# A change to a kernel

A Trainium2 kernel in Tile. Each change is traced through the code before it is run; then its result is given, and at the end why.

## The inputs

From the reference program:

~~~python
D_MODEL = 2048
BATCH = 1
SEQ = 512
DEPTH = 1
CTX_LEN = 256
GRID_W = 64
MIX_WIDTH = D_MODEL
POOL_WIDTH = 3 * MIX_WIDTH // 4
SSM_WIDTH = MIX_WIDTH - POOL_WIDTH
POOL_WINDOWS = (2, 4, 8, 16)
N_POOL_GROUPS = len(POOL_WINDOWS)
POOL_GROUP = POOL_WIDTH // N_POOL_GROUPS
SSM_GROUP = 16
N_SSM_GROUPS = SSM_WIDTH // SSM_GROUP
SSM_STATE = 64
D_FF = 5632
CONV_K = 3
DT_MIN, DT_MAX = 1e-3, 1e-1
EPS = 1e-6
kernel_name = "hybrid_pool_s5_prefix_dit_block"
_drawn_inputs = setup_inputs
def setup_inputs(seed: int = 0) -> dict:
    key = jax.random.key(seed)
    ks = jax.random.split(key, 26)
    f32 = jnp.float32
    nrm = lambda k, shape, s: jax.random.normal(k, shape, f32) * s
    G, P, H = N_SSM_GROUPS, SSM_STATE, SSM_GROUP
    a_im_base = jnp.pi * jnp.arange(P, dtype=f32)
    return {
        "x": nrm(ks[0], (BATCH, SEQ, D_MODEL), 1.0),
        "c": nrm(ks[1], (BATCH, D_MODEL), 1.0),
        "ctx": nrm(ks[2], (BATCH, CTX_LEN, D_MODEL), 1.0),
        "c_ctx": nrm(ks[3], (D_MODEL,), 1.0),
        "w_ada": nrm(ks[4], (DEPTH, D_MODEL, 6 * D_MODEL), 0.5 * D_MODEL ** -0.5),
        "b_ada": nrm(ks[5], (DEPTH, 6 * D_MODEL), 0.02),
        "w_in": nrm(ks[6], (DEPTH, D_MODEL, MIX_WIDTH), D_MODEL ** -0.5),
        "w_pool": nrm(ks[7], (DEPTH, N_POOL_GROUPS, POOL_GROUP, POOL_GROUP), POOL_GROUP ** -0.5),
        "pool_scale": 1.0 + nrm(ks[8], (DEPTH, POOL_WIDTH), 0.02),
        "ssm_a_re": -0.5 + nrm(ks[9], (DEPTH, 2, G, P), 0.01),
        "ssm_a_im": a_im_base + nrm(ks[10], (DEPTH, 2, G, P), 0.01),
        "ssm_log_dt": jax.random.uniform(ks[11], (DEPTH, 2, G), f32, math.log(DT_MIN), math.log(DT_MAX)),
        "ssm_b_re": nrm(ks[12], (DEPTH, 2, G, P, H), (2 * H) ** -0.5),
        "ssm_b_im": nrm(ks[13], (DEPTH, 2, G, P, H), (2 * H) ** -0.5),
        "ssm_c_re": nrm(ks[14], (DEPTH, 2, G, H, P), P ** -0.5),
        "ssm_c_im": nrm(ks[15], (DEPTH, 2, G, H, P), P ** -0.5),
        "ssm_d": nrm(ks[16], (DEPTH, SSM_WIDTH), 1.0),
        "w_glu": nrm(ks[17], (DEPTH, SSM_WIDTH, SSM_WIDTH), SSM_WIDTH ** -0.5),
        "w_out": nrm(ks[18], (DEPTH, MIX_WIDTH, D_MODEL), MIX_WIDTH ** -0.5),
        "g_pre_mix": 1.0 + nrm(ks[19], (DEPTH, D_MODEL), 0.02),
        "g_post_mix": 1.0 + nrm(ks[20], (DEPTH, D_MODEL), 0.02),
        "g_pre_ffn": 1.0 + nrm(ks[21], (DEPTH, D_MODEL), 0.02),
        "g_post_ffn": 1.0 + nrm(ks[22], (DEPTH, D_MODEL), 0.02),
        "w_up": nrm(ks[23], (DEPTH, D_MODEL, 2 * D_FF), D_MODEL ** -0.5),
        "w_conv": nrm(ks[24], (DEPTH, CONV_K, CONV_K, 2 * D_FF), 1.0 / CONV_K),
        "w_down": nrm(ks[25], (DEPTH, D_FF, D_MODEL), D_FF ** -0.5),
    }
def setup_inputs(seed=0):
    import zlib
    import numpy as np
    out = dict(_drawn_inputs(seed))
    spreads = {}
    factors = {'ctx': 64.0,
     'c_ctx': 64.0,
     'pool_scale': 8.0,
     'ssm_a_re': 64.0,
     'ssm_a_im': 43.272,
     'ssm_log_dt': 49.936,
     'ssm_b_re': 59.224,
     'ssm_b_im': 64.0,
     'ssm_c_re': 57.904,
     'ssm_c_im': 63.184,
     'g_pre_mix': 8.0,
     'g_post_mix': 8.0,
     'g_pre_ffn': 18.704,
     'g_post_ffn': 32.967}
    for name, (base, spread) in spreads.items():
        noise = np.random.default_rng([zlib.crc32(name.encode()), seed]).standard_normal(out[name].shape)
        drawn = base * np.exp(spread * noise) if base else spread * noise
        out[name] = __import__('jax').numpy.asarray(drawn.astype(out[name].dtype))
    for name, factor in factors.items():
        out[name] = (out[name] * factor).astype(out[name].dtype)
    return out
~~~

## The kernel

This version passes the check below. Parts that the changes do not touch are left out, as marked.

~~~python
import math
from contextlib import ExitStack
import numpy as np
import concourse.bass as bass
import concourse.tile as tile
from concourse import mybir
import concourse._compat as _compat
def _warn_once_fixed(msg, *args, **kwargs):
    pass
_compat.warn_once_per_call_stack = _warn_once_fixed
try:
    _compat.log.warn_once_per_call_stack = _warn_once_fixed
except Exception:
    pass
F32 = mybir.dt.float32
F32R = mybir.dt.float32r
BF = mybir.dt.bfloat16
I32 = mybir.dt.int32
AF = mybir.ActivationFunctionType
OP = mybir.AluOpType
D = 2048
KT = 16
NCTX = 256
NLAT = 512
G, P, H = 32, 64, 16
DFF = 5632
NP = DFF // 128
EPS = 1e-6
T = 8
NCH = 96
WINS = (2, 4, 8, 16)
GRP = 4
NGRP = NP // GRP
class Stream:
    def __init__(self, nc, pool, pages, ahead, dahead, bufs):
        self.nc, self.pool, self.pages, self.ahead, self.dahead = nc, pool, pages, ahead, dahead
        self.bufs = bufs
        self.raws, self.made, self.i = [], [], 0
    def load(self, upto):
        while len(self.raws) < min(upto, len(self.pages)):
            key, ap = self.pages[len(self.raws)]
            n = ap.shape[-1]
            if key[:2] == ("uh", 1):
                raw = self.big("rawb", F32)
            else:
                raw = self.pool.tile([128, 1024], F32, name="raw", tag="raw", bufs=self.bufs[0])
            self.nc.sync.dma_start(raw[:, :n], ap)
            self.raws.append(raw)
    def make(self, upto):
        nc = self.nc
        while len(self.made) < min(upto, len(self.pages)):
# ... lines 52 to 59 left out
            else:
                hi = self.pool.tile([128, 1024], F32R, name="whi", tag="whi", bufs=self.bufs[1])
                lo = self.pool.tile([128, 1024], F32R, name="wlo", tag="wlo", bufs=self.bufs[2])
            nc.scalar.activation(hi[:, :n], raw[:, :n], AF.Copy)
            nc.vector.tensor_tensor(lo[:, :n], raw[:, :n], hi[:, :n].bitcast(F32), op=OP.subtract)
            self.made.append((key, hi, lo))
    def get(self, key):
        self.make(self.i + 1 + self.ahead)
        k, hi, lo = self.made[self.i]
        assert k == key, (k, key)
        self.made[self.i] = None
        self.i += 1
        return hi, lo
class Threads:
    def __init__(self, share):
        self.th, self.page, self.share, self.debt = [], 0, share, 0.0
    def add(self, gen, prio=2):
        t = [gen, self.page, False, prio]
        self.th.append(t)
        self.th.sort(key=lambda u: u[3])
        return t
    def _step(self, t):
        try:
            c, lag = next(t[0])
            t[1] = self.page + lag
            return c
        except StopIteration:
            t[2] = True
            self.th.remove(t)
            return 0.0
    def tick(self, us=5.2):
        self.page += us / 5.2
        left = us * self.share - self.debt
        for t in list(self.th):
            while not t[2] and t[1] <= self.page and left > 0:
                left -= self._step(t)
        self.debt = max(0.0, -left)
    def drain(self):
        self.finish(*list(self.th))
    def finish(self, *ts):
        for t in ts:
            while not t[2]:
                self.page = max(self.page, t[1])
                self._step(t)
def emit(tc, A, out, xs_dram, dbg=None):
    nc = tc.nc
    V, S, PO, PE = nc.vector, nc.scalar, nc.gpsimd, nc.tensor
    es = ExitStack()
    es.enter_context(tc.manual_schedule())
    sb = es.enter_context(tc.tile_pool(name="sb", bufs=1))
    ps = es.enter_context(tc.tile_pool(name="ps", bufs=8, space=bass.MemoryType.PSUM))
    ring = es.enter_context(tc.tile_pool(name="ring", bufs=1))
    NPG = 28
    u_dram = nc.dram_tensor("u_scratch", (4, 128, 768), F32, kind="Internal").ap()
    e_dram = nc.dram_tensor("e_scratch", (8, 16, 960), F32, kind="Internal").ap()
    def dump(name, ap):
        if dbg is not None and name in dbg:
            nc.sync.dma_start(dbg[name], ap)
    def shaped(t, shape, parts=slice(0, 128)):
        n = 1
        for x in shape:
# ... lines 121 to 130 left out
    def pg(name, shape=(1024,), dt=F32, parts=128):
        return shaped(sb.tile([128, 1024], dt, name=name, tag="pg", bufs=NPG), shape, slice(0, parts))
    def bank(name, cols=512, parts=128):
        t = ps.tile([128, 512], F32, name=name, tag="bank")
        return t[:parts, :cols]
    def cst(name, shape, dt=F32):
        return sb.tile(shape, dt, name=name, tag=name)
    def gvload(ap, q=None):
        r = ring.tile([128, 1024], F32, name="gv", tag="gv", bufs=2)
        nc.sync.dma_start(r[:], ap)
        return r
    def mm3(o, ahi, alo, bhi, blo, start, stop):
        PE.matmul(o, ahi, bhi, start=start, stop=False)
        PE.matmul(o, ahi, blo, start=False, stop=False)
        PE.matmul(o, alo, bhi, start=False, stop=stop)
    pages = [(("ws", i), A["w_ssm"][i]) for i in range(8)]
    GLU = 3
    GO = (3, 2, 1, 0)
    BO = [3 * g + k for g in GO for k in range(3)]
# ... lines 150 to 159 left out
    NH = 2
# ... lines 161 to 175 left out
    W = Stream(nc, ring, pages, 1, 1, (2, 2, 2))
    W.big = lambda name, dt=F32R: sb.tile([128, 1024], dt, name=name, tag="pg", bufs=NPG)
    bg = Threads(0.76)
    phA = ExitStack()
    pa = phA.enter_context(tc.tile_pool(name="pa", bufs=1))
    ph0 = ExitStack()
    p0 = ph0.enter_context(tc.tile_pool(name="p0", bufs=1))
    colp = cst("colp", [128, 12, 16])
    nc.scalar.dma_start(colp[:], A["cols"])
    bcol, gcol, ccol = colp[:, 0:6, :], colp[:, 6:10, :], colp[:, 10:12, :]
    ssp = pg("ssp", (3, 32))
    nc.scalar.dma_start(ssp, A["ssm_s"])
    srow = pa.tile([128, 2048], F32, name="srow")
    xrow = p0.tile([128, 2048], F32, name="xrow")
    ident = cst("ident", [128, 128])
    nc.scalar.dma_start(ident[:], A["ident"])
    pscol = cst("pscol", [128, 12])
    rcnt = cst("rcnt", [128, 4, 16])
    hmask = cst("hmask", [128, 16])
    sbr = pg("sbr", (2, 32, 16))
    BBt = pa.tile([128, 1024], F32, name="bb")
    BB = BBt[:].rearrange("p (r g h) -> p r g h", r=2, g=32)
    PIOt = pa.tile([128, 1024], F32, name="pio")
    PINOUT = PIOt[:].rearrange("p (a s r g) -> p a s r g", a=2, s=8, r=2)
    PIN, POUT = PINOUT[:, 0], PINOUT[:, 1]
    L8 = cst("l8", [128, 4, 32])
    ones = cst("ones", [128, 128])
    V.memset(ones[:], 1.0)
    scr = cst("scr", [128, 1024], BF)
    scol = cst("scol", [128, 16, 2])
    S.activation(scol[:, :, 0], ccol[:, 0, :], AF.Silu)
    S.activation(scol[:, :, 1], ccol[:, 1, :], AF.Silu)
    b1 = cst("b1", [128, 16])
    V.tensor_scalar(b1[:], bcol[:, 1, :], 1.0, None, op0=OP.add)
    sm = p0.tile([128, 12, 32], F32, name="sm")
    smi = p0.tile([128, 32], I32, name="smi")
    tb = p0.tile([128, 32, 16], F32, name="tb")
    PWp = pg("pw", (9, 2, 32))
    def Z(i):
        return sm[:, i, :]
    def ptt(o, a, b, op):
        PO.tensor_tensor(o, a, b, op=op)
    def pts(o, a, s1, op0, s2=None, op1=None):
        if s2 is None:
            PO.tensor_scalar(o, a, s1, None, op0=op0)
        else:
            PO.tensor_scalar(o, a, s1, s2, op0=op0, op1=op1)
    def pround(o, a, scale):
        pts(o, a, scale, OP.mult)
        pts(o, o, 12582912.0, OP.add)
        pts(o, o, -12582912.0, OP.add)
    def paxpy(y, x, c, t):
        pts(t, x, c, OP.mult)
        ptt(y, y, t, OP.add)
    def exp_acc(o, x, t1, t2, t3, t4):
        pts(t2, x, -190.0, OP.max, 190.0, OP.min)
        pround(t1, t2, 1.4426950408889634)
        paxpy(t2, t1, -0.693359375, t4)
        paxpy(t2, t1, 2.12194440e-4, t4)
        cs = [1.0 / math.factorial(k) for k in range(8)]
# ... lines 236 to 245 left out
    are, aim, ldt = ssp[:, 0, :], ssp[:, 1, :], ssp[:, 2, :]
# ... lines 247 to 249 left out
    def discretise1():
        ptt(Z(8), are, are, OP.mult)
        ptt(Z(9), aim, aim, OP.mult)
        ptt(Z(9), Z(8), Z(9), OP.add)
        exp_acc(Z(0), ldt, Z(4), Z(5), Z(6), Z(7))
        ptt(Z(1), are, Z(0), OP.mult)
        exp_acc(Z(2), Z(1), Z(4), Z(5), Z(6), Z(7))
        ptt(Z(1), aim, Z(0), OP.mult)
        pround(Z(4), Z(1), 1.0 / (2 * math.pi))
        for c in (c1, c2, c3):
            paxpy(Z(1), Z(4), -c, Z(7))
        pts(Z(1), Z(1), 3.1415925, OP.min, -3.1415925, OP.max)
    def discretise2():
        S.activation(Z(5), Z(1), AF.Sin)
        S.activation(Z(6), Z(1), AF.Sin, scale=0.5)
        V.reciprocal(Z(8), Z(9))
    def discretise3():
        ptt(Z(6), Z(6), Z(6), OP.mult)
        pts(Z(6), Z(6), -2.0, OP.mult, 1.0, OP.add)
        PO.memset(PWp[:, 0, 0, :], 1.0)
        PO.memset(PWp[:, 0, 1, :], 0.0)
        lr, li = PWp[:, 1, 0, :], PWp[:, 1, 1, :]
        ptt(lr, Z(2), Z(6), OP.mult)
        ptt(li, Z(2), Z(5), OP.mult)
        pts(Z(4), lr, -1.0, OP.add)
        ptt(Z(0), Z(4), are, OP.mult)
        ptt(Z(1), li, aim, OP.mult)
        ptt(Z(0), Z(0), Z(1), OP.add)
        ptt(Z(1), li, are, OP.mult)
        ptt(Z(2), Z(4), aim, OP.mult)
        ptt(Z(1), Z(1), Z(2), OP.subtract)
        ptt(Z(0), Z(0), Z(8), OP.mult)
        ptt(Z(1), Z(1), Z(8), OP.mult)
        fr = Z(0).unsqueeze(2).to_broadcast([128, 32, 16])
        fi = Z(1).unsqueeze(2).to_broadcast([128, 32, 16])
        ptt(BB[:, 0], sbr[:, 0], fr, OP.mult)
        ptt(tb[:], sbr[:, 1], fi, OP.mult)
        ptt(BB[:, 0], BB[:, 0], tb[:], OP.subtract)
        ptt(BB[:, 1], sbr[:, 1], fr, OP.mult)
        ptt(tb[:], sbr[:, 0], fi, OP.mult)
        ptt(BB[:, 1], BB[:, 1], tb[:], OP.add)
        tw = tb[:].rearrange("p a b -> p (a b)")
        for e0, n, m in ((1, 1, 1), (1, 2, 2), (1, 4, 4)):
            b = PWp[:, m]
            br_ = b[:, 0, :].unsqueeze(1).to_broadcast([128, n, 32])
            bi_ = b[:, 1, :].unsqueeze(1).to_broadcast([128, n, 32])
            ar_, ai_ = PWp[:, e0:e0 + n, 0, :], PWp[:, e0:e0 + n, 1, :]
            orr, oi = PWp[:, e0 + m:e0 + m + n, 0, :], PWp[:, e0 + m:e0 + m + n, 1, :]
            t1 = tw[:, :n * 32].rearrange("p (a b) -> p a b", a=n)
            ptt(orr, ar_, br_, OP.mult)
            ptt(t1, ai_, bi_, OP.mult)
            ptt(orr, orr, t1, OP.subtract)
            ptt(oi, ar_, bi_, OP.mult)
            ptt(t1, ai_, br_, OP.mult)
            ptt(oi, oi, t1, OP.add)
    def discretise4():
        PO.tensor_copy(PIN[0:64], PWp[0:64, 0:8])
        PO.tensor_copy(PIN[64:128], PWp[64:128, 0:8][:, ::-1])
        PO.tensor_copy(POUT[0:64], PWp[0:64, 1:9])
        PO.tensor_copy(POUT[64:128], PWp[64:128, 1:9][:, ::-1])
        PO.tensor_copy(L8[:, 0, :], PWp[:, 8, 0, :])
        PO.tensor_copy(L8[:, 1, :], PWp[:, 8, 0, :])
        pts(L8[:, 2, :], PWp[:, 8, 1, :], -1.0, OP.mult)
        PO.tensor_copy(L8[:, 3, :], PWp[:, 8, 1, :])
    xl, xc = [None] * 8, [None] * 4
    ssl, ssc = bank("ssl"), bank("ssc", 256)
    sc_sh = cst("scsh", [128, 2, 2, 16])
    sacc = cst("sacc", [128, 2, 2, 16])
    hT = [None] * KT
    hc = [None] * 4
    def rstd_of(sumsq, v, r, t):
        V.tensor_scalar(v, sumsq, 1.0 / D, EPS, op0=OP.mult, op1=OP.add)
        S.activation(r, v, AF.Abs_reciprocal_sqrt)
        V.tensor_tensor(t, r, r, op=OP.mult)
        V.tensor_tensor(t, t, v, op=OP.mult)
        V.tensor_scalar(t, t, -0.5, 1.5, op0=OP.mult, op1=OP.add)
        V.tensor_tensor(r, r, t, op=OP.mult)
# ... lines 327 to 340 left out
    rounds = {}
    early = {}
    def at(r, f):
        rounds.setdefault(r, []).append(f)
    def pre(r, f):
        early.setdefault(r, []).append(f)
    ada = {}
    def ada_round(R):
        q, j = divmod(R, 8)
        if j == 0:
            ada[q] = bank(f"ada{q}", 512, 2)
        t = p0.tile([128, 2, 512], F32, name="adak", tag="adak", bufs=4)
        nc.sync.dma_start(t[:], A["ada_k"][q, j])
        n, hf = 4 * q + j // 2, j % 2
        if R % 2:
            r = gvload(A["ada_n"][0, n, hf])
        else:
            r = p0.tile([128, 1024], F32, name="gv0", tag="gv0", bufs=2)
            nc.sync.dma_start(r[:], A["ada_n"][0, n, hf])
        for k in range(2):
            PE.matmul(ada[q], scol[:, 2 * j + k, :], t[:, k, :], start=(j == 0 and k == 0), stop=(j == 7 and k == 1))
        for f in early.pop(R, []):
            f()
        cs = slice(hf * 1024, (hf + 1) * 1024)
        V.scalar_tensor_tensor(scr[:], r[:], 1.0, srow[:, cs], op0=OP.mult, op1=OP.mult,
                               accum_out=sacc[:, hf, 0, n:n + 1])
        V.scalar_tensor_tensor(scr[:], r[:], 1.0, xrow[:, cs], op0=OP.mult, op1=OP.mult,
                               accum_out=sacc[:, hf, 1, n:n + 1])
    def ada_row(q):
        row = p0.tile([2, 512], F32, name="adar", tag="adar", bufs=1)
        S.activation(row[:], ada[q], AF.Copy)
        ada[q] = row
    def ada_cols(q):
        row = ada[q]
        tp = bank(f"adat{q}", 8)
        for k in range(4):
            PE.transpose(tp[:, 2 * k:2 * k + 2], row[:, k * 128:(k + 1) * 128], ident[0:2, 0:2])
        sl = slice(4 * q, 4 * q + 4)
        tpv = tp.rearrange("p (k s) -> p s k", s=2)
        def bc(c):
            return c.unsqueeze(1).to_broadcast([128, 2, 4])
        V.tensor_tensor(sc_sh[:, 1, :, sl], sacc[:, 0, :, sl], sacc[:, 1, :, sl], op=OP.add)
        V.tensor_tensor(sc_sh[:, 1, :, sl], sc_sh[:, 1, :, sl], bc(bcol[:, 0, sl]), op=OP.add)
        V.tensor_tensor(sc_sh[:, 0, :, sl], tpv, bc(b1[:, sl]), op=OP.add)
        V.tensor_tensor(sc_sh[:, 0, :, sl], sc_sh[:, 0, :, sl], bc(gcol[:, 0, sl]), op=OP.mult)
    def h_mul(kt):
        x = xl[kt // 2][:, kt % 2, :]
        V.scalar_tensor_tensor(x, x, sc_sh[:, 0, 0, kt:kt + 1], rst[:, :512], op0=OP.mult, op1=OP.mult)
        h = pg(f"hT{kt}", (2, 512), F32R)
        hT[kt] = h
        S.activation(h[:, 0, :], x, AF.Identity, bias=sc_sh[:, 1, 0, kt:kt + 1])
    def h_lo(kt):
        x = xl[kt // 2][:, kt % 2, :]
        h = hT[kt]
        V.scalar_tensor_tensor(h[:, 1, :], x, sc_sh[:, 1, 0, kt:kt + 1], h[:, 0, :].bitcast(F32), op0=OP.add,
                               op1=OP.subtract)
    def hc_hi(q):
        hch, hcl = pg(f"hch{q}", (4, 256), F32R), pg(f"hcl{q}", (4, 256), F32R)
        hc[q] = (hch, hcl)
        for k in range(4):
            kt = 4 * q + k
            c = xc[q][:, k, :]
            S.activation(c, c, AF.Identity, scale=sc_sh[:, 0, 1, kt:kt + 1], bias=sc_sh[:, 1, 1, kt:kt + 1])
        S.activation(hch, xc[q], AF.Copy)
    def hc_lo(q):
        V.tensor_tensor(hc[q][1], xc[q], hc[q][0].bitcast(F32), op=OP.subtract)
    ul, uc2 = [None] * 4, [None] * 2
    wcur = {}
    def u_piece(q, j, gb, ctx):
# ... lines 410 to 420 left out
        for k in range(2):
# ... lines 422 to 427 left out
            mm3(o, whi[:, c], wlo[:, c], bh, bl, q == 0 and kk == 0 and not (ctx and gb % 2),
                q == 3 and kk == 3 and (not ctx or gb % 2 == 1))
    rst = p0.tile([128, 768], F32, name="rst")
    def rstd_x():
        rv, rt = pg("rv", (768,)), pg("rt", (768,))
        for sl, o in ((slice(0, 512), ssl), (slice(512, 768), ssc)):
            rstd_of(o, rv[:, sl], rst[:, sl], rt[:, sl])
        for q in range(4):
            PO.tensor_tensor(xc[q], xc[q], rst[:, 512:].unsqueeze(1).to_broadcast([128, 4, 256]), op=OP.mult)
    for q in range(4):
        b = 8 * (q + 1)
        at(b - 1, lambda q=q: ada_row(q))
        pre(b, lambda q=q: ada_cols(q))
        pre(b, lambda q=q: h_mul(4 * q))
        pre(b + 1, lambda q=q: (h_mul(4 * q + 1), hc_hi(q)))
        pre(b + 1, lambda q=q: h_lo(4 * q))
        pre(b + 2, lambda q=q: (h_mul(4 * q + 2), h_lo(4 * q + 1)))
        at(b + 3, lambda q=q: (h_mul(4 * q + 3), hc_lo(q)))
        at(b + 4, lambda q=q: h_lo(4 * q + 2))
        at(b + 5, lambda q=q: h_lo(4 * q + 3))
        ps_ = [(j, gb, c) for j in range(2) for c in (0, 1) for gb in range(4)]
        for n, (j, gb, c) in enumerate(ps_):
# ... lines 450 to 455 left out
        tv = t.rearrange("p (g s h) -> p g s h", g=n, s=8)
# ... lines 457 to 462 left out
        eng.tensor_tensor(o_i, o_i, tv, op=OP.add)
        yield cost, 0
    def mi_build(k, t, tmp):
        g0 = 4 * k
        m = t.rearrange("p (r g i h) -> p r g i h", r=2, g=4, i=8)
        for _ in cmul_build(m[:, 0], m[:, 1], BB[:, 0, g0:g0 + 4, :], BB[:, 1, g0:g0 + 4, :], PIN, g0, 4, PO, tmp):
            pass
        return m
    mis, mts = {}, {}
    NMT = 6
    def mt_half(k, r):
        if r == 0:
            mts[k] = pg(f"mt{k}", (2, 4, 128))
        tp = bank("mtp")
        for g in range(4):
            PE.transpose(tp[:, g * 128:(g + 1) * 128], mis[k][:, r, g].rearrange("p i h -> p (i h)"), ident[:])
        S.activation(mts[k][:, r], tp.rearrange("p (g c) -> p g c", g=4), AF.Copy)
    def cond_rows():
        dgs = pg("dgs")
        for n in range(8):
            o = bank("crow")
            for k in range(4):
                dg = dgs[:, (4 * n + k) % 8 * 128:(4 * n + k) % 8 * 128 + 128]
                kt = 4 * (n // 2) + k
                V.tensor_scalar(dg, ident[:], scol[:, kt, n % 2:n % 2 + 1], None, op0=OP.mult)
                PE.matmul(o[:, k * 128:(k + 1) * 128], ones[:], dg, start=True, stop=True)
            S.activation((srow, xrow)[n % 2][:, n // 2 * 512:n // 2 * 512 + 512], o, AF.Copy)
    for k in range(NMT):
        at(13 + 3 * k, lambda k=k: mis.update({k: mi_build(k, pg("mi"), tb[:].rearrange("p a b -> p (a b)"))}))
        for r in range(2):
            at(13 + 4 + 3 * k + r, lambda k=k, r=r: mt_half(k, r))
    at(4, rstd_x)
    at(5, discretise4)
    at(6, lambda: W.load(2))
    at(9, lambda: W.make(2))
    for i in range(8):
# ... lines 499 to 501 left out
    for n in range(12):
# ... lines 503 to 505 left out
        if n == 6:
            nc.sync.dma_start(sbr, A["ssm_b"])
        if n == 8:
            discretise2()
            discretise3()
        if n % 3 == 2:
            ada_round(n // 3)
    for t, k in ((pscol, "pool_scale"), (rcnt, "rcnt"), (hmask, "hmask")):
        nc.sync.dma_start(t[:], A[k])
    for R in range(4, max(rounds) + 1):
        if R < 32:
            ada_round(R)
        for f in early.pop(R, []) + rounds.get(R, []):
            f()
    W.dahead = 1
# ... lines 521 to 523 left out
    p1 = ph1.enter_context(tc.tile_pool(name="p1", bufs=1))
    phb = ExitStack()
    pb = phb.enter_context(tc.tile_pool(name="pb", bufs=1))
    B = pb.tile([128, NCH, 2, 32], F32, name="B")
    upad = p1.tile([128, 528], F32, name="up")
    V.memset(upad[:, 0:8], 0.0)
    V.memset(upad[:, 520:528], 0.0)
    UT, SN, YG = [None] * 4, [None] * 4, [None] * 4
    pcx = {}
    def front():
        def mi_next(k):
            if k < 8:
                cm = pb.tile([128, 512], F32, name="cm", tag="cm", bufs=1)
                mis[k] = mi_build(k, pb.tile([128, 1024], F32, name="mi", tag="mi", bufs=1)[:], cm[:])
        for gb in range(4):
            uc = pg(f"uc{gb}", (8, NCH))
            S.activation(uc[:, ::-1, 32:], ul[gb].rearrange("p (c i) -> p i c", i=8), AF.Copy)
            S.activation(uc[:, ::-1, 0:32], uc2[gb // 2][:, gb % 2 * 256:gb % 2 * 256 + 256].rearrange(
# ... lines 542 to 570 left out
                    S.activation(dst[64:128, 0:32][:, ::-1], bv[64:128, 0:32], AF.Copy)
                    S.activation(dst[64:128, 32:96][:, ::-1], bv[64:128, 32:96], AF.Copy)
                yield 0.0, 0.2
        for s in range(1, NCH):
            t1 = pb.tile([128, 2, 2, 32], F32, name="sct", tag="sct", bufs=2)
            PO.tensor_tensor(t1[:, 0], B[:, s - 1, ::-1], L8[:, 2:4], op=OP.mult)
            PO.tensor_tensor(t1[:, 1], B[:, s - 1], L8[:, 0:2], op=OP.mult)
            PO.tensor_tensor(B[:, s], B[:, s], t1[:, 0], op=OP.add)
            PO.tensor_tensor(B[:, s], B[:, s], t1[:, 1], op=OP.add)
        yield 0.0, 25
        for gb in range(4):
            t = pg(f"SN{gb}", (2, 8, 64))
            SN[gb] = t
            for r in range(2):
                src = B[:, 31:95, r, 8 * gb:8 * gb + 8].rearrange("p c g -> p g c")
                sg = 1.0 if r == 0 else -1.0
                S.activation(t[0:64, r], src[0:64], AF.Copy, scale=sg)
                S.activation(t[64:128, r], src[64:128][:, :, ::-1], AF.Copy, scale=sg)
# ... lines 589 to 591 left out
        pc = phc.enter_context(tc.tile_pool(name="pc", bufs=1))
        pcx["es"] = phc
        R = [pc.tile([128, 4, 15, 16], F32, name=f"R{r}") for r in range(2)]
        for r in range(2):
            PO.memset(R[r][0:64, :, 0:7, :], 0.0)
            PO.memset(R[r][64:128, :, 8:15, :], 0.0)
        yg0 = pc.tile([128, 1024], F32, name="yg")
        cls, Mis, ygs = {}, {}, {0: yg0}
        def y_unit(u):
            gb, hf = divmod(u, 2)
            if gb == 2 and hf == 0:
                ygs[1] = sb.tile([128, 1024], F32, name="yg2", tag="pg", bufs=NPG)
            pp = slice(64 * (gb % 2), 64 * (gb % 2) + 64)
            yg = shaped(ygs[gb // 2], (8, 8, 16), pp)
            YG[gb] = yg
            cl, mi = cls.pop(u)[0], Mis.pop(u)
            yb = bank("yb")[pp]
            for g in range(4):
                gg = 4 * hf + g
                o = yb[:, g * 128:(g + 1) * 128]
                PE.matmul(o, SN[gb][:, 0, gg, :], cl[0][:, g].rearrange("p s h -> p (s h)"), start=True, stop=False)
                PE.matmul(o, SN[gb][:, 1, gg, :], cl[1][:, g].rearrange("p s h -> p (s h)"), start=False, stop=False)
                PE.matmul(o, UT[gb][:, gg, 32:96], mi[:, g].rearrange("p j h -> p (j h)"), start=False, stop=True)
            S.activation(yg[:, :, 4 * hf:4 * hf + 4, :].rearrange("p j g h -> p g j h"),
                         yb.rearrange("p (g j h) -> p g j h", g=4, j=8), AF.Gelu_apprx_tanh)
# ... lines 617 to 629 left out
        def cl_build(u):
            g4 = slice(4 * u, 4 * u + 4)
            cu = pc.tile([128, 2, 4, 16], F32, name="cu", tag="cu", bufs=3)
            nc.sync.dma_start(cu[:], A["ssm_c"][:, :, g4, :])
            du = pc.tile([16, 4, 16], F32, name="du", tag="du", bufs=3)
            nc.sync.dma_start(du[:], A["ssm_d"][:, g4, :])
            PO.tensor_tensor(du[:], du[:], hmask[0:16].unsqueeze(1).to_broadcast([16, 4, 16]), op=OP.mult)
            cl = [pc.tile([128, 4, 8, 16], F32, name=f"cl{r}", tag=f"cl{r}", bufs=3)[:] for r in range(2)]
            cm = p1.tile([128, 528], F32, name="cm", tag="ps2", bufs=2)
            for _ in cmul_build(cl[0], cl[1], cu[:, 0], cu[:, 1], POUT, 4 * u, 4, PO, cm[:, :512]):
                pass
            cls[u] = (cl, cu, du)
        def window(u):
            cl, cu, _ = cls[u]
            for r in range(2):
                sg = 1.0 if r == 0 else -1.0
                S.activation(R[r][0:64, :, 8:15, :], cl[r][0:64, :, 0:7, :], AF.Copy, scale=sg)
                S.activation(R[r][64:128, :, 0:7, :], cl[r][64:128, :, 1:8, :], AF.Copy, scale=sg)
                S.activation(R[r][:, :, 7, :], cu[:, r], AF.Copy, scale=sg)
# ... lines 649 to 653 left out
        for u in range(9):
            if u > 0:
                mi = pc.tile([128, 4, 8, 16], F32, name="Mi", tag="Mi", bufs=2)
# ... lines 657 to 660 left out
            if u < 8:
                du = cls[u][2]
                E = pc.tile([16, 4, 15, 16], F32, name="E", tag="E", bufs=1)
# ... lines 664 to 688 left out
    def u_block(b):
        o = bank(f"ub{b}")
        for j in range(2):
            whi, wlo = W.get(("wp", 2 * b + j))
            for k in range(8):
                h = hT[8 * j + k]
                c = slice(k * 128, (k + 1) * 128)
                mm3(o, whi[:, c], wlo[:, c], h[:, 0, :], h[:, 1, :], j == 0 and k == 0, j == 1 and k == 7)
                if k % 2 == 1 and (j == 0 or k < 7):
                    bg.tick(1.3)
            if j == 0 and b == BO[-1]:
                bg.finish(*pb_t)
                phs[0] = bg.add(phsplit(GO[0]), 1)
        u = upad
        bg.finish(*pb_t[-1:])
        S.activation(u[:, 8:520], o, AF.Copy)
        t = bg.add(pool_block(b, u), 1)
        bg.tick(1.3)
        return t
    def pool_block(b, u):
# ... lines 709 to 713 left out
        while st < w:
            a = p1.tile([128, 528], F32, name="ps2", tag="ps2", bufs=2)
# ... lines 716 to 737 left out
    def phsplit(gi):
        for k in range(3):
            b = 3 * gi + k
            t = pg(f"ph{b}", (2, 512), F32R)
            phl[b] = t
            n = BO.index(b)
            src = pblk[n // 2][:, n % 2, :]
            S.activation(t[:, 0, :], src, AF.Copy)
            V.tensor_tensor(t[:, 1, :], src, t[:, 0, :].bitcast(F32), op=OP.subtract)
            yield 0.6, 0
# ... lines 748 to 760 left out
    def pool_evict(gi, os):
        for db in range(3):
            b = 3 * gi + db
            m = pg(f"mx{b}", (2, 512), F32R)
            mixT[b] = m
            S.activation(m[:, 0, :], os[db], AF.Copy, scale=pscol[:, b:b + 1])
            V.scalar_tensor_tensor(m[:, 1, :], os[db], pscol[:, b:b + 1], m[:, 0, :].bitcast(F32), op0=OP.mult,
                                   op1=OP.subtract)
            yield 0.65, 0
# ... lines 770 to 772 left out
    def gemv():
        todo = [(c, n, hf) for c in range(3) for n in range(16) for hf in range(2)]
        tiles = []
        for x in range(len(todo)):
            while len(tiles) < min(x + 2, len(todo)):
                c, nt, hf = todo[len(tiles)]
                tiles.append(gvload(A["ada_n"][1 + c, nt, hf]))
            c, nt, hf = todo[x]
            V.scalar_tensor_tensor(scr[:], tiles[x][:], 1.0, srow[:, hf * 1024:(hf + 1) * 1024], op0=OP.mult,
                                   op1=OP.mult, accum_out=gacc[:, hf, c, nt:nt + 1])
            tiles[x] = None
            gv_state[0] = x + 1
            if nt == 15 and hf == 1:
                gfin(c)
            yield 1.8, 0
    def gfin(c):
        a = acol[:, c, :]
        V.tensor_tensor(a, gacc[:, 0, c, :], gacc[:, 1, c, :], op=OP.add)
        V.tensor_tensor(a, a, bcol[:, 2 + c, :], op=OP.add)
        if c in (0, 3):
            V.tensor_tensor(a, a, gcol[:, 1 if c == 0 else 3, :], op=OP.mult)
        elif c == 2:
            V.tensor_scalar(a, a, 1.0, None, op0=OP.add)
            V.tensor_tensor(a, a, gcol[:, 2, :], op=OP.mult)
# ... lines 797 to 819 left out
    def glu():
        os = [bank(f"glu{cb}") for cb in range(4)]
        for j in range(2):
            whi, wlo = W.get(("wg", j))
            for cb in range(4):
                for k in range(2):
                    c = slice(k * 512 + cb * 128, k * 512 + cb * 128 + 128)
                    y = yTr[2 * j + k]
                    mm3(os[cb], whi[:, c], wlo[:, c], y[:, 0, :], y[:, 1, :], j == 0 and k == 0, j == 1 and k == 1)
            bg.tick()
        bg.add(glu_evict(os), 0)
    def glu_evict(os):
        for cb in range(4):
            s = p1.tile([128, 528], F32, name="sg", tag="ps2", bufs=2)
            S.activation(s[:, :512], os[cb], AF.Sigmoid)
            V.tensor_tensor(s[:, :512], s[:, :512], yT[cb // 2][:, cb % 2, :], op=OP.mult)
            m = pg(f"mx{12 + cb}", (2, 512), F32R)
            mixT[12 + cb] = m
            S.activation(m[:, 0, :], s[:, :512], AF.Copy)
            V.tensor_tensor(m[:, 1, :], s[:, :512], m[:, 0, :].bitcast(F32), op=OP.subtract)
            yield 1.2, 0
    def rows_of(c, r, pool, tag, bufs):
        dgs = pool.tile([128, 1024], F32, name="dg", tag=tag, bufs=bufs)
        for q in range(4):
            o = bank("rowb")
            for k in range(4):
                dg = dgs[:, ((4 * q + k) % 8) * 128:((4 * q + k) % 8 + 1) * 128]
                V.tensor_scalar(dg, ident[:], acol[:, c, 4 * q + k:4 * q + k + 1], None, op0=OP.mult)
            yield 1.0, 0.3
            for k in range(4):
                dg = dgs[:, ((4 * q + k) % 8) * 128:((4 * q + k) % 8 + 1) * 128]
                PE.matmul(o[:, k * 128:(k + 1) * 128], ones[:], dg, start=True, stop=True)
            S.activation(r[q // 2][:, q % 2, :], o, AF.Copy)
    P3 = {}
    def second_half():
        bg.finish(fr_t)
        pcx["es"].close()
        P3["es"] = ExitStack()
        P3["p"] = p3 = P3["es"].enter_context(tc.tile_pool(name="p3", bufs=1))
        P3["arow"] = [p3.tile([128, 2, 512], F32, name=f"arow{j}")[:] for j in range(2)]
        while gv_state[0] < 32:
            bg._step(gv_t)
        glu()
        P3["ar_t"] = bg.add(rows_of(0, P3["arow"], p3, "dg", 1), 0)
        def loads():
            yield 0.0, 2
            for t in range(2):
                for j in range(2):
                    load_xin(t, j)
                    yield 0.0, 1
# ... lines 870 to 872 left out
    def rows_rstd(a, c, n):
        V.tensor_reduce(a[:, :, 12], a[:, :, c:c + n], op=OP.add, axis=mybir.AxisListType.X)
        rstd_of(a[:, :, 12], a[:, :, 13], a[:, :, 14], a[:, :, 15])
        return [a[:, k, 14:15] for k in range(a.shape[1])]
    def gate_piece(acc, row, t, d, o, eng):
        m = acc[t][d // 2][:, d % 2, :]
        V.tensor_tensor(m, m, o, op=OP.add)
        S.activation(scr[:, :512], m, AF.Square, accum_out=st8[:, t, d:d + 1])
        yield 0.65, 0
        eng.tensor_tensor(m, m, row[d // 2][:, d % 2, :], op=OP.mult)
        yield 0.65 if eng is V else 0.0, 0
    xin = {}
    def load_xin(t, j):
        xin[t, j] = P3["p"].tile([128, 1024], F32, name="xin", tag="xin", bufs=4)
        nc.sync.dma_start(xin[t, j][:], A["x_nat"][t, :, j * 1024:(j + 1) * 1024])
    def block_end(rep, d, os):
        bg.finish(P3["ar_t"])
        for t in range(2):
            yield from gate_piece(macc, P3["arow"], 2 * rep + t, d, os[t], V if d == 3 or (rep == 1 and d >= 3) else PO)
    def flat(a):
        return a.rearrange("p a b -> p (a b)")
    def norm_pair(rep):
# ... lines 895 to 926 left out
        cs = slice(rep * 256, rep * 256 + 256)
        for kk in range(8):
# ... lines 929 to 937 left out
            f = P3["p"].tile([128, 2, 256], F32, name="hf", tag="hf", bufs=3)
# ... lines 939 to 953 left out
    phs = {}
    for b in BO:
        pb_t.append(u_block(b))
    for n in range(4):
        if n < 3:
            bg.finish(*pb_t[3 * n:3 * n + 6])
            phs[n + 1] = bg.add(phsplit(GO[n + 1]), 1)
# ... lines 961 to 991 left out
        cs = slice(tp_ * 256, tp_ * 256 + 256)
# ... lines 993 to 1012 left out
    p2 = ph2.enter_context(tc.tile_pool(name="p2", bufs=1))
    wconv = p2.tile([128, 88, 9], F32, name="wconv")
    nc.scalar.dma_start(wconv[:], A["w_conv"])
    zp = [[p2.tile([128, 10, 66], F32, name=f"zp{j}{s}") for s in range(2)] for j in range(2)]
# ... lines 1017 to 1021 left out
    def gemv5():
        for hf in range(2):
            sr = p2.tile([128, 1024], F32, name="srow2", tag="srow2", bufs=1)
            nc.sync.dma_start(sr[:], A["c_row"][:, hf * 1024:(hf + 1) * 1024])
            S.activation(sr[:], sr[:], AF.Silu)
            for nt in range(16):
                r = gvload(A["ada_n"][4, nt, hf])
                yield 0.0, 1
                V.scalar_tensor_tensor(scr[:], r[:], 1.0, sr[:], op0=OP.mult, op1=OP.mult,
                                       accum_out=gacc[:, hf, 3, nt:nt + 1])
                yield 1.2, 0
        gfin(3)
        yield from rows_of(3, frow, p2, "srow2", 1)
    facc = [[None, None] for _ in range(4)]
    def conv(i):
        res = []
        for j in range(2):
            z = zp[j][i % 2]
            a = p2.tile([128, 8, 64], F32, name=f"cv{j}", tag=f"cv{j}", bufs=2)
# ... lines 1041 to 1056 left out
        gtl = p2.tile([128, 2, 512], F32R, name="g", tag="g", bufs=8)
# ... lines 1058 to 1084 left out
    def evict(gi, d, os):
        for t in range(4):
            f = facc[t][d // 2][:, d % 2, :]
            if gi == NGRP - 1:
                yield from gate_piece(facc, frow, t, d, os[t], PO)
            elif gi == 0:
                S.activation(f, os[t], AF.Copy)
                yield 0.0, 0
            else:
                V.tensor_tensor(f, f, os[t], op=OP.add)
                yield 0.65, 0
# ... lines 1096 to 1133 left out
    def x1_load(n):
        t, j = divmod(n, 2)
        if n < 4:
            x = p2.tile([128, 2, 512], F32R, name="g", tag="g", bufs=8)
            x = x[:].rearrange("p a b -> p (a b)").bitcast(F32)
        else:
            x = pg(f"x1_{t}{j}")
        nc.sync.dma_start(x, xs_dram[t, :, j * 1024:(j + 1) * 1024])
        xin[t, j] = x
    dfw = {}
    def finish_rows(t, r):
        w = 1024 if t < 3 else 512
        for j in range(2):
            f = facc[t][j].rearrange("p a b -> p (a b)")
            for c in range(0, 1024, w):
                fc = f[:, c:c + w]
                if j == 0 or c > 0:
                    V.scalar_tensor_tensor(fc, fc, r, xin[t, j][:, c:c + w], op0=OP.mult, op1=OP.add)
                else:
                    S.activation(fc, fc, AF.Copy, scale=r)
                    PO.tensor_tensor(fc, fc, xin[t, j][:, c:c + w], op=OP.add)
                nc.sync.dma_start(out[t, :, j * 1024 + c:j * 1024 + c + w], fc)
# ... lines 1156 to 1186 left out
def layout(inp):
    def a(n):
        return np.asarray(inp[n])
    def cc(x):
        return np.ascontiguousarray(x)
    def kpage(w, n0, n1, kts):
        K = w.shape[0]
        s = w[:, n0:n1].reshape(K // (128 * kts), kts, 128, n1 - n0)
        return s.transpose(0, 2, 1, 3).reshape(-1, 128, kts * (n1 - n0))
# ... lines 1196 to 1207 left out
    r["w_out2"] = cc(np.stack([kpage(wo[1536:], d * 512, d * 512 + 512, 2) for d in range(4)]))
    r["w_glu"] = cc(kpage(a("w_glu")[0], 0, 512, 2))
    wu = a("w_up")[0].reshape(2, 8, 128, 2, NP, 128)
    r["w_up"] = cc(wu.transpose(4, 3, 0, 2, 1, 5).reshape(NP, 4, 128, 1024))
    wd = a("w_down")[0].reshape(NGRP, GRP // 2, 2, 128, 4, 512)
    r["w_down"] = cc(wd.transpose(0, 4, 1, 3, 2, 5).reshape(NGRP, 4, GRP // 2, 128, 1024))
    wa = a("w_ada")[0]
    r["ada_k"] = cc(np.stack([kpage(wa, 2048 + q * 512, 2048 + q * 512 + 512, 2) for q in range(4)])
                    .reshape(4, 8, 128, 2, 512))
    n = [wa[:, c * 2048:(c + 1) * 2048].T.reshape(16, 128, 2, 1024).transpose(0, 2, 1, 3) for c in (0, 2, 3, 4, 5)]
    r["ada_n"] = cc(np.stack(n))
    def col(v):
        return v.reshape(-1, 128).T
    ba = a("b_ada")[0]
    cols = [col(ba[c * 2048:(c + 1) * 2048]) for c in range(6)]
# ... lines 1223 to 1236 left out
    r["hmask"] = cc(np.tile(np.eye(16, dtype=np.float32), (8, 1)))
# ... lines 1238 to 1247 left out
def kernel(**inputs):
# ... lines 1249 to 1252 left out
    A = {k: nc.dram_tensor("in_" + k, v.shape, mybir.dt.from_np(v.dtype), kind="ExternalInput").ap()
         for k, v in arrays.items()}
    o = nc.dram_tensor("out", (4, 128, D), F32, kind="ExternalOutput").ap()
    xs = nc.dram_tensor("x1_scratch", (4, 128, D), F32, kind="Internal").ap()
# ... lines 1257 to 1261 left out
~~~

## The check

Each version is built for the chip and then run in the instruction-level simulator with its race detector on. The run must end, and the outputs must be finite and agree with the reference within bounds. A version can fail by a data race, a semaphore race, a deadlock, NaN or inf, wrong values, a read of memory that it has not written, or a refusal by the build. The simulator fills memory that was never written with NaN and refuses most reads of bytes that still belong to an earlier tile. Tile gives a tile its slot at its first write; tiles of one tag take their slots in the order in which the code first writes them, while other ready work may be reordered; a deadlock over slots is found when the kernel is built.

## Change 1, to the kernel above

~~~diff
--- before.py
+++ after.py
@@ -186,7 +186,6 @@
     ssp = pg("ssp", (3, 32))
     nc.scalar.dma_start(ssp, A["ssm_s"])
     srow = pa.tile([128, 2048], F32, name="srow")
-    xrow = p0.tile([128, 2048], F32, name="xrow")
     ident = cst("ident", [128, 128])
     nc.scalar.dma_start(ident[:], A["ident"])
     pscol = cst("pscol", [128, 12])
@@ -198,13 +197,20 @@
     PIOt = pa.tile([128, 1024], F32, name="pio")
     PINOUT = PIOt[:].rearrange("p (a s r g) -> p a s r g", a=2, s=8, r=2)
     PIN, POUT = PINOUT[:, 0], PINOUT[:, 1]
-    L8 = cst("l8", [128, 4, 32])
+    L16 = cst("l16", [128, 4, 32])
+    lpt = pa.tile([128, 1024], F32, name="lp4")
+    lp = {"4": lpt[:].rearrange("p (k r g) -> p k r g", k=8, r=4)}
     ones = cst("ones", [128, 128])
     V.memset(ones[:], 1.0)
     scr = cst("scr", [128, 1024], BF)
-    scol = cst("scol", [128, 16, 2])
+    scol = p0.tile([128, 16, 32], F32, name="scol")
+    V.memset(scol[:], 0.0)
     S.activation(scol[:, :, 0], ccol[:, 0, :], AF.Silu)
     S.activation(scol[:, :, 1], ccol[:, 1, :], AF.Silu)
+    sel = cst("sel", [128, 2])
+    V.tensor_tensor(sel[:], ident[:, 0:2], ident[:, 32:34], op=OP.add)
+    V.tensor_tensor(sel[:], sel[:], ident[:, 64:66], op=OP.add)
+    V.tensor_tensor(sel[:], sel[:], ident[:, 96:98], op=OP.add)
     b1 = cst("b1", [128, 16])
     V.tensor_scalar(b1[:], bcol[:, 1, :], 1.0, None, op0=OP.add)
     sm = p0.tile([128, 12, 32], F32, name="sm")
@@ -307,14 +313,30 @@
         PO.tensor_copy(PIN[64:128], PWp[64:128, 0:8][:, ::-1])
         PO.tensor_copy(POUT[0:64], PWp[0:64, 1:9])
         PO.tensor_copy(POUT[64:128], PWp[64:128, 1:9][:, ::-1])
-        PO.tensor_copy(L8[:, 0, :], PWp[:, 8, 0, :])
-        PO.tensor_copy(L8[:, 1, :], PWp[:, 8, 0, :])
-        pts(L8[:, 2, :], PWp[:, 8, 1, :], -1.0, OP.mult)
-        PO.tensor_copy(L8[:, 3, :], PWp[:, 8, 1, :])
+        lw = pg("lw", (10, 2, 32))
+        PO.tensor_copy(lw[:, 1], PWp[:, 8])
+        tw = tb[:].rearrange("p a b -> p (a b)")
+        for e0, o0, n, m in ((1, 2, 1, 1), (1, 3, 2, 2), (1, 5, 4, 4), (8, 9, 1, 8)):
+            br_ = lw[:, m, 0, :].unsqueeze(1).to_broadcast([128, n, 32])
+            bi_ = lw[:, m, 1, :].unsqueeze(1).to_broadcast([128, n, 32])
+            ar_, ai_ = lw[:, e0:e0 + n, 0, :], lw[:, e0:e0 + n, 1, :]
+            orr, oi = lw[:, o0:o0 + n, 0, :], lw[:, o0:o0 + n, 1, :]
+            t1 = tw[:, :n * 32].rearrange("p (a b) -> p a b", a=n)
+            ptt(orr, ar_, br_, OP.mult)
+            ptt(t1, ai_, bi_, OP.mult)
+            ptt(orr, orr, t1, OP.subtract)
+            ptt(oi, ar_, bi_, OP.mult)
+            ptt(t1, ai_, br_, OP.mult)
+            ptt(oi, oi, t1, OP.add)
+        l4 = lp["4"]
+        for o, i in ((l4, slice(1, 9)), (L16[:].unsqueeze(1), slice(9, 10))):
+            PO.tensor_copy(o[:, :, 0], lw[:, i, 0])
+            PO.tensor_copy(o[:, :, 1], lw[:, i, 0])
+            pts(o[:, :, 2], lw[:, i, 1], -1.0, OP.mult)
+            PO.tensor_copy(o[:, :, 3], lw[:, i, 1])
     xl, xc = [None] * 8, [None] * 4
     ssl, ssc = bank("ssl"), bank("ssc", 256)
     sc_sh = cst("scsh", [128, 2, 2, 16])
-    sacc = cst("sacc", [128, 2, 2, 16])
     hT = [None] * KT
     hc = [None] * 4
     def rstd_of(sumsq, v, r, t):
@@ -346,43 +368,33 @@
         early.setdefault(r, []).append(f)
     ada = {}
     def ada_round(R):
-        q, j = divmod(R, 8)
+        q, w, j = R // 8, R // 4 % 2, R % 4
         if j == 0:
-            ada[q] = bank(f"ada{q}", 512, 2)
-        t = p0.tile([128, 2, 512], F32, name="adak", tag="adak", bufs=4)
-        nc.sync.dma_start(t[:], A["ada_k"][q, j])
-        n, hf = 4 * q + j // 2, j % 2
-        if R % 2:
-            r = gvload(A["ada_n"][0, n, hf])
-        else:
-            r = p0.tile([128, 1024], F32, name="gv0", tag="gv0", bufs=2)
-            nc.sync.dma_start(r[:], A["ada_n"][0, n, hf])
-        for k in range(2):
-            PE.matmul(ada[q], scol[:, 2 * j + k, :], t[:, k, :], start=(j == 0 and k == 0), stop=(j == 7 and k == 1))
+            ada[q, w] = bank(f"ada{q}{w}")
+        t = p0.tile([128, 4, 512], F32, name="adak", tag="adak", bufs=3)
+        nc.sync.dma_start(t[:], A["ada_k"][q, w, j])
+        for g in range(4):
+            PE.matmul(ada[q, w][32 * g:32 * g + 32, :], scol[:, 4 * j + g, :], t[:, g, :], start=j == 0, stop=j == 3)
         for f in early.pop(R, []):
             f()
-        cs = slice(hf * 1024, (hf + 1) * 1024)
-        V.scalar_tensor_tensor(scr[:], r[:], 1.0, srow[:, cs], op0=OP.mult, op1=OP.mult,
-                               accum_out=sacc[:, hf, 0, n:n + 1])
-        V.scalar_tensor_tensor(scr[:], r[:], 1.0, xrow[:, cs], op0=OP.mult, op1=OP.mult,
-                               accum_out=sacc[:, hf, 1, n:n + 1])
-    def ada_row(q):
-        row = p0.tile([2, 512], F32, name="adar", tag="adar", bufs=1)
-        S.activation(row[:], ada[q], AF.Copy)
-        ada[q] = row
-    def ada_cols(q):
-        row = ada[q]
+    def ada_row(q, w):
+        row = p0.tile([128, 512], F32, name="adar", tag="adar", bufs=2)
+        S.activation(row[:], ada[q, w], AF.Copy)
+        ada[q, w] = row
+    def ada_cols(q, w):
+        row = ada.pop((q, w))
         tp = bank(f"adat{q}", 8)
         for k in range(4):
-            PE.transpose(tp[:, 2 * k:2 * k + 2], row[:, k * 128:(k + 1) * 128], ident[0:2, 0:2])
+            PE.matmul(tp[:, 2 * k:2 * k + 2], row[:, k * 128:(k + 1) * 128], sel[:], start=True, stop=True)
         sl = slice(4 * q, 4 * q + 4)
         tpv = tp.rearrange("p (k s) -> p s k", s=2)
         def bc(c):
             return c.unsqueeze(1).to_broadcast([128, 2, 4])
-        V.tensor_tensor(sc_sh[:, 1, :, sl], sacc[:, 0, :, sl], sacc[:, 1, :, sl], op=OP.add)
-        V.tensor_tensor(sc_sh[:, 1, :, sl], sc_sh[:, 1, :, sl], bc(bcol[:, 0, sl]), op=OP.add)
-        V.tensor_tensor(sc_sh[:, 0, :, sl], tpv, bc(b1[:, sl]), op=OP.add)
-        V.tensor_tensor(sc_sh[:, 0, :, sl], sc_sh[:, 0, :, sl], bc(gcol[:, 0, sl]), op=OP.mult)
+        if w == 0:
+            V.tensor_tensor(sc_sh[:, 0, :, sl], tpv, bc(b1[:, sl]), op=OP.add)
+            V.tensor_tensor(sc_sh[:, 0, :, sl], sc_sh[:, 0, :, sl], bc(gcol[:, 0, sl]), op=OP.mult)
+        else:
+            V.tensor_tensor(sc_sh[:, 1, :, sl], tpv, bc(bcol[:, 0, sl]), op=OP.add)
     def h_mul(kt):
         x = xl[kt // 2][:, kt % 2, :]
         V.scalar_tensor_tensor(x, x, sc_sh[:, 0, 0, kt:kt + 1], rst[:, :512], op0=OP.mult, op1=OP.mult)
@@ -433,11 +445,13 @@
         for sl, o in ((slice(0, 512), ssl), (slice(512, 768), ssc)):
             rstd_of(o, rv[:, sl], rst[:, sl], rt[:, sl])
         for q in range(4):
-            PO.tensor_tensor(xc[q], xc[q], rst[:, 512:].unsqueeze(1).to_broadcast([128, 4, 256]), op=OP.mult)
+            V.tensor_tensor(xc[q], xc[q], rst[:, 512:].unsqueeze(1).to_broadcast([128, 4, 256]), op=OP.mult)
     for q in range(4):
         b = 8 * (q + 1)
-        at(b - 1, lambda q=q: ada_row(q))
-        pre(b, lambda q=q: ada_cols(q))
+        at(b - 5, lambda q=q: ada_row(q, 0))
+        pre(b - 3, lambda q=q: ada_cols(q, 0))
+        at(b - 1, lambda q=q: ada_row(q, 1))
+        pre(b, lambda q=q: ada_cols(q, 1))
         pre(b, lambda q=q: h_mul(4 * q))
         pre(b + 1, lambda q=q: (h_mul(4 * q + 1), hc_hi(q)))
         pre(b + 1, lambda q=q: h_lo(4 * q))
@@ -479,14 +493,13 @@
         S.activation(mts[k][:, r], tp.rearrange("p (g c) -> p g c", g=4), AF.Copy)
     def cond_rows():
         dgs = pg("dgs")
-        for n in range(8):
+        for n in range(4):
             o = bank("crow")
             for k in range(4):
                 dg = dgs[:, (4 * n + k) % 8 * 128:(4 * n + k) % 8 * 128 + 128]
-                kt = 4 * (n // 2) + k
-                V.tensor_scalar(dg, ident[:], scol[:, kt, n % 2:n % 2 + 1], None, op0=OP.mult)
+                V.tensor_scalar(dg, ident[:], scol[:, 4 * n + k, 0:1], None, op0=OP.mult)
                 PE.matmul(o[:, k * 128:(k + 1) * 128], ones[:], dg, start=True, stop=True)
-            S.activation((srow, xrow)[n % 2][:, n // 2 * 512:n // 2 * 512 + 512], o, AF.Copy)
+            S.activation(srow[:, n * 512:n * 512 + 512], o, AF.Copy)
     for k in range(NMT):
         at(13 + 3 * k, lambda k=k: mis.update({k: mi_build(k, pg("mi"), tb[:].rearrange("p a b -> p (a b)"))}))
         for r in range(2):
@@ -510,6 +523,8 @@
             discretise3()
         if n % 3 == 2:
             ada_round(n // 3)
+            for f in rounds.get(n // 3, []):
+                f()
     for t, k in ((pscol, "pool_scale"), (rcnt, "rcnt"), (hmask, "hmask")):
         nc.sync.dma_start(t[:], A[k])
     for R in range(4, max(rounds) + 1):
@@ -529,7 +544,7 @@
     V.memset(upad[:, 0:8], 0.0)
     V.memset(upad[:, 520:528], 0.0)
     UT, SN, YG = [None] * 4, [None] * 4, [None] * 4
-    pcx = {}
+    pcx, ub_done = {}, []
     def front():
         def mi_next(k):
             if k < 8:
@@ -571,13 +586,27 @@
                     S.activation(dst[64:128, 0:32][:, ::-1], bv[64:128, 0:32], AF.Copy)
                     S.activation(dst[64:128, 32:96][:, ::-1], bv[64:128, 32:96], AF.Copy)
                 yield 0.0, 0.2
-        for s in range(1, NCH):
-            t1 = pb.tile([128, 2, 2, 32], F32, name="sct", tag="sct", bufs=2)
-            PO.tensor_tensor(t1[:, 0], B[:, s - 1, ::-1], L8[:, 2:4], op=OP.mult)
-            PO.tensor_tensor(t1[:, 1], B[:, s - 1], L8[:, 0:2], op=OP.mult)
-            PO.tensor_tensor(B[:, s], B[:, s], t1[:, 0], op=OP.add)
-            PO.tensor_tensor(B[:, s], B[:, s], t1[:, 1], op=OP.add)
-        yield 0.0, 25
+        l4 = lp["4"]
+        def cma(x, y, p, n):
+            for r, sl in ((slice(None, None, -1), slice(2, 4)), (slice(None), slice(0, 2))):
+                t = pb.tile([128, 512], F32, name="sct", tag="cm", bufs=1)
+                tv = t[:, :n * 64].rearrange("p (n r g) -> p n r g", n=n, r=2)
+                V.tensor_tensor(tv, y[:, :, r], p[:, sl].unsqueeze(1).to_broadcast([128, n, 2, 32]), op=OP.mult)
+                V.tensor_tensor(x, x, tv, op=OP.add)
+            return 0.26 + n * 0.27
+        for c0 in (0, 16):
+            yield cma(B[:, c0 + 1:c0 + 16:2], B[:, c0:c0 + 15:2], l4[:, 0], 8), 0
+        for w, n, p in ((2, 8, l4[:, 1]), (4, 4, l4[:, 3]), (8, 2, l4[:, 7]), (16, 1, L16[:])):
+            yield cma(B[:, 2 * w - 1:32:2 * w], B[:, w - 1:31:2 * w], p, n), 0
+        yield cma(B[:, 32:33], B[:, 31:32], l4[:, 0], 1), 0
+        for m in range(1, 8):
+            yield cma(B[:, 32 + m:96:8], B[:, 31 + m:95:8], l4[:, 0], 8), 0
+        for s in range(1, 7):
+            yield cma(B[:, 39 + 8 * s:40 + 8 * s], B[:, 31 + 8 * s:32 + 8 * s], l4[:, 7], 1), 0
+        for m in range(7):
+            yield cma(B[:, 40 + m:96:8], B[:, 39:95:8], l4[:, m], 7), 0
+        while not ub_done:
+            yield 0.0, 1
         for gb in range(4):
             t = pg(f"SN{gb}", (2, 8, 64))
             SN[gb] = t
@@ -595,8 +624,7 @@
         for r in range(2):
             PO.memset(R[r][0:64, :, 0:7, :], 0.0)
             PO.memset(R[r][64:128, :, 8:15, :], 0.0)
-        yg0 = pc.tile([128, 1024], F32, name="yg")
-        cls, Mis, ygs = {}, {}, {0: yg0}
+        cls, Mis, ygs = {}, {}, {0: lpt}
         def y_unit(u):
             gb, hf = divmod(u, 2)
             if gb == 2 and hf == 0:
@@ -776,7 +804,7 @@
         for x in range(len(todo)):
             while len(tiles) < min(x + 2, len(todo)):
                 c, nt, hf = todo[len(tiles)]
-                tiles.append(gvload(A["ada_n"][1 + c, nt, hf]))
+                tiles.append(gvload(A["ada_n"][c, nt, hf]))
             c, nt, hf = todo[x]
             V.scalar_tensor_tensor(scr[:], tiles[x][:], 1.0, srow[:, hf * 1024:(hf + 1) * 1024], op0=OP.mult,
                                    op1=OP.mult, accum_out=gacc[:, hf, c, nt:nt + 1])
@@ -856,7 +884,7 @@
         pcx["es"].close()
         P3["es"] = ExitStack()
         P3["p"] = p3 = P3["es"].enter_context(tc.tile_pool(name="p3", bufs=1))
-        P3["arow"] = [p3.tile([128, 2, 512], F32, name=f"arow{j}")[:] for j in range(2)]
+        P3["arow"] = [t[:].rearrange("p (a b) -> p a b", a=2) for t in (BBt, PIOt)]
         while gv_state[0] < 32:
             bg._step(gv_t)
         glu()
@@ -954,6 +982,7 @@
     phs = {}
     for b in BO:
         pb_t.append(u_block(b))
+    ub_done.append(True)
     for n in range(4):
         if n < 3:
             bg.finish(*pb_t[3 * n:3 * n + 6])
@@ -1025,7 +1054,7 @@
             nc.sync.dma_start(sr[:], A["c_row"][:, hf * 1024:(hf + 1) * 1024])
             S.activation(sr[:], sr[:], AF.Silu)
             for nt in range(16):
-                r = gvload(A["ada_n"][4, nt, hf])
+                r = gvload(A["ada_n"][3, nt, hf])
                 yield 0.0, 1
                 V.scalar_tensor_tensor(scr[:], r[:], 1.0, sr[:], op0=OP.mult, op1=OP.mult,
                                        accum_out=gacc[:, hf, 3, nt:nt + 1])
@@ -1212,9 +1241,9 @@
     wd = a("w_down")[0].reshape(NGRP, GRP // 2, 2, 128, 4, 512)
     r["w_down"] = cc(wd.transpose(0, 4, 1, 3, 2, 5).reshape(NGRP, 4, GRP // 2, 128, 1024))
     wa = a("w_ada")[0]
-    r["ada_k"] = cc(np.stack([kpage(wa, 2048 + q * 512, 2048 + q * 512 + 512, 2) for q in range(4)])
-                    .reshape(4, 8, 128, 2, 512))
-    n = [wa[:, c * 2048:(c + 1) * 2048].T.reshape(16, 128, 2, 1024).transpose(0, 2, 1, 3) for c in (0, 2, 3, 4, 5)]
+    r["ada_k"] = cc(np.stack([kpage(wa, o + q * 512, o + q * 512 + 512, 4) for q in range(4) for o in (2048, 0)])
+                    .reshape(4, 2, 4, 128, 4, 512))
+    n = [wa[:, c * 2048:(c + 1) * 2048].T.reshape(16, 128, 2, 1024).transpose(0, 2, 1, 3) for c in (2, 3, 4, 5)]
     r["ada_n"] = cc(np.stack(n))
     def col(v):
         return v.reshape(-1, 128).T
~~~

### Trace

1. The hunks, in order.
 - `xrow` goes from p0. `L8` becomes constant `L16`; new page-size tile `lpt` in pool pa. `scol` moves to p0 as [128,16,32] with a memset; new constant `sel` [128,2].
 - `discretise4`: page `lw` (10,2,32), scratch `tb`, fills `lp["4"]` and `L16`. `sacc` goes.
 - `ada_round`, `ada_row`, `ada_cols`: four column tiles in one bank per (q,w), `adak` bufs 3, `adar` bufs 2, reduction by `sel`.
 - `rstd_x` multiplies on V; callbacks at b-5, b-3, b-1, b.
 - `cond_rows` writes only `srow`; rounds 0 to 3 now run callbacks.
 - The scan becomes `cma` steps on V, tag "cm"; `ub_done` gates the rest of `front`.
 - `yg` reuses `lpt`; `arow` reuses `BBt` and `PIOt`.
 - `ada_n` indices drop by one; the host layout of `ada_k` and `ada_n` follows.

2. Do the host pages match the indices? `kpage(wa, o + q*512, ..., 4)` gives (4,128,2048), row group j holding K tiles 4j to 4j+3. The eight items are ordered q outer, (2048, 0) inner, hence `[q, w, j]` with w=0 the scale chunk and w=1 the shift chunk. `scol[:, 4 * j + g, :]` meets `t[:, g, :]`: the same K tile 4j+g. At R=0 q=0,w=0,j=0; at R=13 q=1,w=1,j=1; at R=31 q=3,w=1,j=3. `ada_n` now holds chunks 2,3,4,5; `gemv` takes c=0..2 and `gemv5` takes 3, the old chunks. Matched.

3. Do four starts in one bank destroy each other? Outputs are `[32 * g:32 * g + 32, :]`, M=32, stationary [128,32], moving N=512: one 2 KiB bank. The Trainium skill's PSUM page says a first matmul clears bits over the bank times the quadrants it writes, and that different quadrants are independent groups. Each g owns one quadrant, starts at j=0 and accumulates at j=1,2,3. The TensorE page permits column tiles at 0/32/64/96. They are column tiles of the same row tile, so the row-tile collision does not arise.

4. Does the reduction give the right column? `sel[p,s]` sums identity columns s, 32+s, 64+s, 96+s, so it is 1 exactly where p%32==s, for s 0 and 1. Columns 2..31 of `scol` are zeroed by `V.memset(scol[:], 0.0)` before the two Silu writes, so no NaN enters rows that `sel` multiplies by zero. `row` is [128,512], all written by the copy. `tp[:, 2k:2k+2]` is [128,2], each matmul complete in itself, so repeated `start=True` in that bank does no harm. w=0 adds b1 and multiplies by g; w=1 adds bcol 0. These are the former formulas.

5. Are rows ready when read? `ada[0,0]` ends at R=3. `at(b - 5)` puts its copy in rounds[3], which the main loop from 4 would skip; the added `for f in rounds.get(n // 3, [])` runs it at n=11. `pre(5)` then does `ada_cols(0,0)`. `ada[0,1]` ends at R=7, is copied there, and is read at `pre(8)`, ahead of `h_mul(0)`, registered later in the same list. For q=3: b=32, copy at 27, columns at 29, copy at 31, columns at 32 by the main loop. `adar` has two slots and never more than one live row.

6. Could PSUM run out? At R=13 a bank for `ada[1,1]`, one for `adat1`, and the u accumulators (four `ul`, two `uc2`; `u_piece` is partly left out) make eight at most. The old pre(b) moment had the same eight: the new round's ada, adat and six. `mtp` waits for adat, whose V reads are emitted at once inside `ada_cols`, before `mtp`. No wait turns back on itself.

7. Are the powers right? `lw[:,1]` is PWp's eighth power. (1,2,1,1) gives index 2; (1,3,2,2) gives 3,4; (1,5,4,4) gives 5..8; (8,9,1,8) gives 9 = 8+8... that is exponent 16 stored at index 9. `l4` k=0..7 copies 1..8; `L16` copies 9. Index 0 of `lw` is unwritten but no line reads it. t1 takes at most 128 of tb's 512 columns. Page `lw` lives within round 5, when ssp's last use (`discretise3`) is past, and before the 16 hT and 8 hc pages; the 28 slots are not pressed there by the printed lines.

8. The scan by hand. c0=0: x=1,3..15, y=0,2..14, 8 each; c0=16 likewise. w=2: x=3,7..31, y=1,5..29, 8, power 2. w=4: x=7,15,23,31, y=3,11,19,27, power 4. w=8: x=15,31, y=7,23, power 8. w=16: x=31, y=15, power 16. So B[31] is the full prefix. Then 32 += L·31. m=1: 33,41..89 from 32,40..88; m=7: 39..95 from 38..94. s=1: 47 from 39 with power 8; s=6: 87 from 79. m=0: 40..88 from 39..87 power 1; m=6: 46..94 power 7. The reader takes `B[:, 31:95]`, 31 to 94. All of these are complete; positions 0..30 and 95 are partial and no printed line reads them.

9. Does `cma` read what it has just changed? Per call x and y are disjoint positions, so the second r pass still sees the old y. Rows 2:4 hold -im, +im against swapped y, as before. `tv` needs n*64 ≤ 512; n=8 fits exactly. Tag "cm" has one slot of the same [128,512] shape; each `sct` tile is written and read on V in adjacent instructions, with Tile supplying the waits that the Vector page demands for read-after-write. Free patterns are n,2,32: three dims.

10. Can `while not ub_done` spin for ever? `finish` loops until done, so any `finish` of `front` before `ub_done.append(True)` would never return. Inside `u_block` only `pb_t` threads are finished; `tick` leaves after one yield since lag is 1. The printed finish of `fr_t` is in `second_half`, whose call is in unseen lines after the BO loop's definitions; its work (glu, wout) belongs after the blocks. No printed line finishes it early.

11. Reused buffers. `lpt`: last reads are the scan's l4 operands, emitted before `y_unit` writes; Tile orders them. `BBt` and `PIOt`: last uses are matmuls and cl builds inside `front`, finished before `rows_of`. Pool pa already has to outlast `gemv`'s `srow` reads; its closing line is not printed, though it was opened beneath p3.

12. Space: p0 changes by -8192 +8192 -8192 +2048 +2048 = -4096, pa +4096, constants slightly down. With pb open the growth is 4096-1024, under 3 KiB; its total cannot be formed. pc and p3 shrink.

13. Forecast: no fault follows from the printed lines. The riskiest access is the four-quadrant accumulation in one bank, closed by the quadrant-wise zero region together with `start=j == 0`; next comes the `ub_done` gate, closed by the append before the pool loop. Residual risk lies in unprinted pool closings and space. A pass is expected.

Verdict before the run: it passes the check (chance of passing: 82 in 100).

### Result

The version passed the check. It also gave the right result on a Trainium2 chip.

## Why change 1 passed

A near version deadlocked:

~~~text
DeadlockException: Deadlock detected!
Tile SN3_2486 (needed by I-2487, InstActivation from kernel.py::614) is waiting for a slot of tag 'pg' of pool 'sb' (bufs=28); all of that tag's slots are held by SN0_2348, SN1_2395, SN2_2438, UT0_1423, UT1_1425, UT2_1427, UT3_1429, hT0_495, hT10_991, hT11_1020, hT12_1164, hT13_1186, hT14_1217, hT15_1233, hT1_504, hT2_529, hT3_539, hT4_673, hT5_701, hT6_739, hT7_767, hT8_926, hT9_953, p11_1904, p3_2310, p5_2451, p7_2093, p9_1590.
If the tiles on a line above must be live at the same time, raise bufs= for their tag or give some of them another tag.
  line 1283, in kernel: with tile.TileContext(nc) as tc:
~~~

From that version to this one:

~~~diff
--- before.py
+++ after.py
@@ -545,5 +545,5 @@
     V.memset(upad[:, 520:528], 0.0)
     UT, SN, YG = [None] * 4, [None] * 4, [None] * 4
-    pcx = {}
+    pcx, ub_done = {}, []
     def front():
         def mi_next(k):
@@ -606,4 +606,6 @@
         for m in range(7):
             yield cma(B[:, 40 + m:96:8], B[:, 39:95:8], l4[:, m], 7), 0
+        while not ub_done:
+            yield 0.0, 1
         for gb in range(4):
             t = pg(f"SN{gb}", (2, 8, 64))
@@ -981,4 +983,5 @@
     for b in BO:
         pb_t.append(u_block(b))
+    ub_done.append(True)
     for n in range(4):
         if n < 3:
~~~

The weak spot is the 28-slot tag "pg". Each `SN{gb}` is a `pg` page first written by `S.activation`, and all 16 `hT` pages are read by every `u_block`, so none is free until the last block's matmuls.

The near version has the new scan without the gate. Its message says SN3 finds all slots held: 16 hT, 4 UT, 3 SN and 5 p pages, 28 in all. The three differing hunks create `ub_done`, hold `front` at `while not ub_done:`, and append only after `for b in BO:`. So the SN writes now follow the last `hT` read in code order. Tile's rule, as given with the check, is that a slot is taken at first write and slot cycles are found at build.

The message does not name the other side of the cycle. Likely the waiting activation stood on S ahead of `nc.scalar.activation(hi[:, :n]` and `S.activation(u[:, 8:520], o, AF.Copy)`, which later blocks need before hT can be released.

In the starting kernel `yield 0.0, 25` delayed the SN pages by 25 units of `self.page`, of which each `bg.tick(1.3)` in `u_block` adds a quarter. Change 1 removed that line, and the gate replaces it with a condition. The gate ends because `tick` leaves after one yield with lag 1, and no printed `finish` of `front` precedes the append.

The trace in hindsight. Right outcome, but the main risk was only half seen. Step 10 decided the gate by asking whether it spins for ever. It never asked what the gate prevents, and step 1 omits the removed `yield 0.0, 25`. Step 12 counted bytes, not `pg` slots.

False: step 8, "positions 0..30 and 95 are partial". Positions 0, 1, 3, 7 and 15 are complete prefixes after the tree; the others in 0..30, and 95, are partial. The finding stands, since SN reads 31 to 94.

The result settles the doubts on unprinted lines for this version: bank lifetimes (step 6), the call of `second_half` (step 10), the closing of pa (step 11) and the space total (step 12). The chip run also bears out the four-quadrant accumulation.

To carry over. When a change replaces a delayed thread step by a faster one, count the slots of the shared tag at the next first write, and check which line keeps that write behind the last reader of the pages still held.
